# A change to a kernel

A Trainium2 kernel in raw Bass. Each change is traced through the code before it is run; then its result is given, and at the end why.

## The inputs

From the reference program:

~~~python
D_MODEL = 1024
BATCH = 1
SEQ = 1024
DEPTH = 2
DEC_BATCH = 1
DEC_SEQ = 64
PAST_LEN = 256
CHUNK = 64
N_MIXERS = 2
N_LRU_LAYERS = (DEPTH + 1) // 2
N_RWKV_LAYERS = DEPTH // 2
LRU_WIDTH = D_MODEL
LRU_BLOCKS = 8
LRU_BLOCK_DIM = LRU_WIDTH // LRU_BLOCKS
LRU_CONV = 4
LRU_C = 8.0
RWKV_HEAD = 64
RWKV_HEADS = D_MODEL // RWKV_HEAD
DECAY_LORA = 64
AAA_LORA = 64
GATE_LORA = 128
D_FF = 3 * D_MODEL
FFN_CONV = 3
RMS_EPS = 1e-6
GN_EPS = 64e-5
kernel_name = 'hybrid_rglru_rwkv7_convffn_stream_step'
~~~

The reference program's inputs, by name, type and shape:

~~~text
x_prompt: float32 [1, 1024, 1024]
x_sample: float32 [1, 64, 1024]
state_lru_conv: float32 [1, 1, 3, 1024]
state_lru_h: float32 [1, 1, 1024]
state_rwkv_shift: float32 [1, 1, 1024]
state_rwkv_wkv: float32 [1, 1, 16, 64, 64]
state_ffn_conv: float32 [2, 1, 2, 6144]
norm_mix: float32 [2, 1024]
norm_ffn: float32 [2, 1024]
norm_final: float32 [1024]
lru_w_x: float32 [1, 1024, 1024]
lru_b_x: float32 [1, 1024]
lru_w_y: float32 [1, 1024, 1024]
lru_b_y: float32 [1, 1024]
lru_conv_w: float32 [1, 4, 1024]
lru_conv_b: float32 [1, 1024]
lru_ga_w: float32 [1, 8, 128, 128]
lru_ga_b: float32 [1, 8, 128]
lru_gx_w: float32 [1, 8, 128, 128]
lru_gx_b: float32 [1, 8, 128]
lru_lambda: float32 [1, 1024]
lru_w_out: float32 [1, 1024, 1024]
lru_b_out: float32 [1, 1024]
rw_mu: float32 [1, 6, 1024]
rw_w_r: float32 [1, 1024, 1024]
rw_w_k: float32 [1, 1024, 1024]
rw_w_v: float32 [1, 1024, 1024]
rw_w_o: float32 [1, 1024, 1024]
rw_w0: float32 [1, 1024]
rw_w1: float32 [1, 1024, 64]
rw_w2: float32 [1, 64, 1024]
rw_a0: float32 [1, 1024]
rw_a1: float32 [1, 1024, 64]
rw_a2: float32 [1, 64, 1024]
rw_g1: float32 [1, 1024, 128]
rw_g2: float32 [1, 128, 1024]
rw_k_k: float32 [1, 1024]
rw_k_a: float32 [1, 1024]
rw_r_k: float32 [1, 16, 64]
rw_ln_w: float32 [1, 1024]
rw_ln_b: float32 [1, 1024]
ffn_w_up: float32 [2, 1024, 6144]
ffn_conv_w: float32 [2, 3, 6144]
ffn_conv_b: float32 [2, 6144]
ffn_w_down: float32 [2, 3072, 1024]
~~~

## The kernel

This version passes the check below. Parts that the changes do not touch are left out, as marked.

~~~python
from contextlib import ExitStack
import numpy as np
import concourse.bass as bass
from concourse import mybir
ALU = mybir.AluOpType
ACT = mybir.ActivationFunctionType
F32 = mybir.dt.float32
F32R = mybir.dt.float32r
P = 128
D = 1024
KT = D // P
SEQ, DEC = 1024, 64
GAP = 4
SAMPLE = SEQ + GAP
COLS = SAMPLE + DEC
HIST = SAMPLE - 1
CH = 3
CW = COLS // CH
PAD = 4
ROW = PAD + COLS
# ... lines 21 to 34 left out
RMS_EPS, GN_EPS = 1e-6, 64e-5
# ... lines 36 to 42 left out
N_TILES = N_LRU + 2 * N_FFN + N_PROJ + N_OUT
# ... lines 44 to 48 left out
C_ONES, C_BD, C_MG = 0, 128, 256
C_LV = 384
# ... lines 51 to 54 left out
class Tally:
# ... lines 56 to 58 left out
    def at(self, name, n):
        unit = 16 if name.startswith("dma_") else 1
        n += name in PRIMED
        assert n > 0, name
        per = self.per.get(name, 0) if self.turn is not None else 0
        return self.sems[name], self.turn * (unit * per) + unit * n if per else unit * n
    def next(self, name, k=1):
        self.n[name] = self.n.get(name, 0) + k
        return self.at(name, self.n[name])
    def own(self):
        return self.at(self.latest, self.n[self.latest])
    def made(self, name, n=None):
        self.n[name] = self.n.get(name, 0) + 1 if n is None else n
        self.latest = name
        return self.sems[name], 16 if name.startswith("dma_") else 1
    def enter(self, turn, per):
        self.turn, self.per, self.start = turn, per, dict(self.n)
    def leave(self, turns):
        for k, v in self.n.items():
            got = v - self.start.get(k, 0)
            if k in ("taken0", "taken1"):
                self.n[k] += self.per.get(k, 0) * (turns - 1)
                continue
            assert got in (0, self.per.get(k, 0)), (self.eng, k, got)
            if got:
                self.n[k] = self.start.get(k, 0) + got * turns
        self.turn, self.per = None, {}
FFN_TURN = dict(w_lo=12, w_hi=12, dma_w0=6, dma_w1=6, conv=8, hist=8, kept=8, tap=16, gelu=4, p_full=4, p_hi=4,
                p_lo=4, dma_fp0=1, dma_fp1=1, dma_fs0=1, dma_fs1=1, acc_ready=24, taken0=12, taken1=12)
FFN_TURNS = (STEPS - 2) // 2
# ... lines 89 to 102 stand in the diff
    return both + ALONE if name == "h_lo1" else both
W_FFN1 = N_LRU
SPILLS = [11, 10, 11]
SLOTS = 4
# ... lines 107 to 112 left out
def build(nc, io):
    ctx = ExitStack()
    with ctx:
        base = -(-nc.sbuf_base // 64) * 64
        def at(name, shape, offset, dt=F32):
            return nc.alloc_sbuf_tensor_at(name, [P] + shape, dt, offset=base + offset)
# ... lines 119 to 122 left out
        t_at = p_at + KT * ROW * 4
        w_at = t_at + 8 * ROW * 4
        c_at = w_at + 24576
        X = at("X", [KT, COLS], x_at)
        HH = at("HH", [KT, COLS], h_at, F32R)
        HL = at("HL", [KT, COLS], l_at, F32R)
# ... lines 129 to 132 left out
        HF = at("HF", [KT, ROW], p_at)
        T = at("T", [8, ROW], t_at)
        TR = at("TR", [8, ROW], t_at, F32R)
# ... lines 136 to 139 left out
        CO = at("CO", [C_LV], o); o += C_LV * 4
        V = at("V", [NV], o); o += NV * 4
        DV = at("DV", [14, KT], o); o += 14 * KT * 4
        GW = [at(f"GW{s}", [2, P], o + 1024 * s) for s in range(2)]; o += 2048
# ... lines 144 to 148 left out
        SR = at("SR", [ROW], o); o += ROW * 4
# ... lines 150 to 188 left out
        SE = [at(f"SE{s}", [CHUNK], o + 256 * s) for s in range(2)]; o += 512
        SS = [at(f"SS{s}", [CHUNK], o + 256 * s) for s in range(2)]; o += 512
        SIN = at("SIN", [CHUNK], o); o += 256
        assert o <= c_at, (o, c_at)
# ... lines 193 to 203 stand in the diff
            s_bon k_bonus k_tv k_vt k_g k_gm k_tb k_bkt k_l0 k_nm k_nti k_nsq k_bx k_lm k_bm k_mb k_mc k_mtc k_om
            k_ra k_rae k_w k_we k_sae k_rp k_rt k_pp k_q k_ch k_s k_y k_ys
            s_mean k_cent k_csq s_var k_gln k_grs k_pn k_pt k_padd k_out""".split()
        sems = {n: ctx.enter_context(nc.semaphore(n)) for n in names}
        def vec(name, k):
            c = VAT[name] + k
            return V[:, c:c + 1]
        ONES, MG = CO[:, 0:P], CO[:, C_MG:C_MG + P]
        HALF = [slice(0, CHUNK), slice(CHUNK, P)]
        scr, scrm = io["scratch"], io["scratch_m"]
        def flat(t):
            return t[:, :, :].rearrange("p n c -> p (n c)")
        def lora_row(i):
# ... lines 217 to 222 stand in the diff
            w = COLS - SEQ
            return t[:, SEQ - w:COLS].rearrange("p (s c) -> p s c", s=2)[:, :, w - keep:w]
        def chunks(t):
            return t.rearrange("p (n c) -> p n c", c=CHUNK)
# ... lines 227 to 233 left out
        def _(sp):
            t = Tally(sp, sems)
            def weight(n, turn=None):
                s = n % 2
                if n >= 2:
                    sp.wait_ge(*t.at("w_lo", n - 1))
                src = io["weights"][n] if turn is None else pick(io["weights"], turn * 12, n)
                sp.dma_start(RAW[s][:, :, :].rearrange("p k c -> p (k c)"), src).then_inc(*t.made(f"dma_w{s}"))
            for j, name in enumerate(PRIMED):
                sp.dma_start(PRIME[:, j, :], io["consts"][:, 0:2]).then_inc(sems[name], 16)
            sp.dma_start(V[:, :], io["vectors"]).then_inc(*t.made("dma_const"))
            sp.dma_start(CO[:, :], io["consts"][:, 0:C_LV]).then_inc(*t.made("dma_const"))
            for k in range(KT):
                sp.dma_start(X[:, k, :], io["xT"][k]).then_inc(*t.made(f"dma_x{k}"))
            weight(0)
            weight(1)
            for q, tile in enumerate((PP, PQ)):
# ... lines 251 to 262 left out
            def ffn(layer, first, convs):
                def step(s, tiles, turn=None):
                    b = s % 2
                    if s:
                        sp.wait_ge(*t.at("conv", convs + 4 * (s - 1)))
                    src = io["ffn_vec"][layer, s] if turn is None else pick(io["ffn_vec"][layer], turn * 2, s)
                    sp.dma_start(FP[b][:, :, :], src).then_inc(*t.made(f"dma_fp{b}"))
                    if s >= 1:
                        keep(s - 1, turn)
                    for q in tiles:
                        weight(q, turn)
                def keep(s, turn=None):
                    sp.wait_ge(*t.next("kept", 4))
                    dst = io["ffn_state"][layer, s] if turn is None else pick(io["ffn_state"][layer], turn * 2, s)
                    sp.dma_start(dst, FS[s % 2][:, :, :, :]).then_inc(*t.made(f"dma_fs{s % 2}"))
                t.n["kept"] = convs_kept[layer]
                w = first + 2
                step(0, range(w, w + 4))
                w += 4
                with sp.Fori(0, FFN_TURNS) as turn:
                    t.enter(turn, FFN_TURN)
                    step(1, range(w, w + 6), turn)
                    step(2, range(w + 6, w + 12), turn)
                    t.leave(FFN_TURNS)
                w += 12 * FFN_TURNS
                step(STEPS - 1, range(w, w + 6))
                keep(STEPS - 1)
                for q in range(w + 6, w + 8):
                    if q < N_TILES:
                        weight(q)
# ... lines 293 to 308 left out
            sp.wait_ge(*t.at("acc_ready", M_OUT - 1))
# ... lines 310 to 316 left out
            sp.wait_ge(*t.at("acc_ready", M_OUT))
# ... lines 318 to 359 left out
            for k in range(4, KT):
                sp.wait_ge(*t.at("h_lo1", lows("h_lo1", 6 * KT) + k - 3))
# ... lines 362 to 368 left out
            ffn(1, W_FFN2, KT + 2 * FT)
            for k in range(KT):
                sp.wait_ge(*t.at("h_full", H_FINAL + k + 1))
                sp.dma_start(io["yT"][k], HF[:, k, PAD:ROW]).then_inc(*t.made(f"dma_y{k % 2}"))
# ... lines 373 to 376 left out
        def _(act):
            t = Tally(act, sems)
            def run(out, in_, func, event, bias=0.0, scale=1.0, n=None, own=True):
                if own and t.latest:
                    act.wait_ge(*t.own())
                act.activation(out, in_, func, bias=bias, scale=scale).then_inc(*t.made(event, n))
            def w_hi(n, ready):
                if n >= N_TILES:
                    return
                act.wait_ge(*t.next(f"dma_w{n % 2}"))
                if ready:
                    act.wait_ge(*t.at("acc_ready", ready))
                run(WH[n % 2][:, :, :], RAW[n % 2][:, :, :], ACT.Copy, "w_hi")
# ... lines 390 to 405 stand in the diff
                if weights in ("both", "two"):
# ... lines 407 to 412 stand in the diff
                run(HH[:, k, :], T[:, 4 + k % 4 if row is None else row, 0:COLS], ACT.Copy, "h_hi")
            act.wait_ge(*t.at("dma_const", 2))
            lam = V[:, VAT["lam"]:VAT["lam"] + KT]
            run(DV[:, 6, :], lam, ACT.Abs, "absv")
            run(DV[:, 6, :], DV[:, 6, :], ACT.Exp, "absv", scale=-1.0)
            run(DV[:, 7, :], lam, ACT.Relu, "absv", scale=-1.0)
            norm(0, lambda k: act.wait_ge(*t.at(f"dma_x{k}", 1)), 0, "both")
            for k in range(KT):
                h_hi(k)
            UB = T[:, 0, PAD:ROW]
            R, I, S, Q = (T[:, r, 0:COLS] for r in (4, 5, 6, 7))
            m, n = M_LRU, 0
            def gates(m, f):
                evacuate(m, row3(R), ACT.Sigmoid, bias=vec("ga_b", f))
                evacuate(m + 1, row3(I), ACT.Sigmoid, bias=vec("gx_b", f))
                if f == 0:
                    act.wait_ge(*t.next("vprep"))
                run(Q, R, ACT.Tanh, "tan", scale=DV[:, 8, f:f + 1])
                run(R, R, ACT.Exp, "tan", scale=DV[:, 12, f:f + 1])
# ... lines 432 to 434 left out
            def p_hi(slot, src):
                act.wait_ge(*t.next("p_full"))
                run(PH[:, slot, :], src, ACT.Copy, "p_hi")
            for g in range(LRU_GROUPS):
                f = 2 * g
                slot = 2 * (g % 2)
                if g:
                    act.wait_ge(*t.at("conv", f))
                evacuate(m, row3(UB), ACT.Identity, bias=vec("b_x", f))
                w_hi(n + 2, m + 1)
                if g:
                    p_hi(3 - slot, S)
                act.wait_ge(*t.at("conv", f + 1))
                evacuate(m + 1, row3(UB), ACT.Identity, bias=vec("b_x", f + 1))
                w_hi(n + 3, m + 2)
                evacuate(m + 2, row3(T[:, 2, 0:COLS]), ACT.Gelu_apprx_tanh, bias=vec("b_y", f))
                w_hi(n + 4, m + 3)
                gates(m + 3, f)
                evacuate(m + 5, row3(T[:, 3, 0:COLS]), ACT.Gelu_apprx_tanh, bias=vec("b_y", f + 1))
                w_hi(n + 5, m + 6)
# ... lines 455 to 457 left out
                if g:
                    w_hi(n + 2, m + 4)
                    w_hi(n + 3, m + 8)
# ... lines 461 to 463 left out
            t.n["conv"] = KT
            assert (m, n) == (M_N1, W_FFN1)
            def added(m0):
                return lambda k: act.wait_ge(*t.at(f"taken{(m0 + k) % 2}", (m0 + k) // 2 + 1))
            def ffn(m, n):
# ... lines 469 to 481 stand in the diff
                def down(m, n):
                    w_hi(n, m + 4)
                    w_hi(n + 1, m + 8)
                    return m + KT, n + 2
                m, n = step(0, m, n)
                with act.Fori(0, FFN_TURNS) as turn:
                    if t.latest:
                        act.wait_ge(*t.own())
                    t.enter(turn, FFN_TURN)
                    a, b = m, n
                    for s in (1, 2):
                        a, b = step(s, a, b)
                        a, b = down(a, b)
                    t.leave(FFN_TURNS)
                m, n = m + 24 * FFN_TURNS, n + 12 * FFN_TURNS
# ... lines 497 to 505 stand in the diff
            def added_and_shift(k):
                if k in (1, 3):
                    act.wait_ge(*t.next("mu_w"))
                    run(TR[:, 6 + k // 2, 0:D], T[:, k // 2, 0:D], ACT.Copy, "sh_hi")
                plus(k)
            norm(m, added_and_shift, n, "two")
# ... lines 512 to 514 left out
            def mix_half():
                nonlocal halves
                if halves < len(MIXES) * KT:
                    j, k = MIXES[halves // KT], halves % KT
                    name = "h_lo1" if k % 2 else "h_lo"
# ... lines 520 to 523 left out
                    elif k == 0:
                        for name in ("h_lo", "h_lo1"):
# ... lines 526 to 528 left out
                    run(T[:, mix_row(halves), 0:COLS], HF[:, k, PAD:ROW], ACT.Copy, "mixhalf", scale=DV[:, j, k:k + 1])
                    halves += 1
            def mix_hi(m, k):
                nonlocal mixed
                if k < KT - 1:
                    act.wait_ge(*t.next("h_used"))
                else:
                    act.wait_ge(*t.at("acc_ready", m + 1))
                h_hi(k, row=mix_row(mixed))
# ... lines 538 to 562 left out
            def spill(m, j, f, func, bias=0.0):
                nonlocal spills
                b = spills % 3
                row = SR[:, 0:COLS] if b == 2 else HF[:, 4, 0:COLS] if spills > 26 and b == 0 else T[:, 6 + b, 0:COLS]
# ... lines 567 to 571 left out
                act.dma_start(scr[j, f], row).then_inc(*t.made(f"dma_spill{b}"))
# ... lines 573 to 578 left out
            for f in range(KT):
# ... lines 580 to 588 left out
                act.wait_ge(*t.at(f"taken{(m + 1) % 2}", (m + 1) // 2 + 1))
# ... lines 590 to 629 left out
            def interval(job):
# ... lines 631 to 731 left out
                if job == JOBS:
                    w_hi(W_OUT, M_OUT)
# ... lines 734 to 761 left out
            rows_in(4, 5)
            act.wait_ge(*t.at("k_out", JOBS))
            act.wait_ge(*t.at("dma_state", 2 * KT))
# ... lines 765 to 773 stand in the diff
        @block.gpsimd
        def _(pool):
            t = Tally(pool, sems)
            def rest(out, full, hi, wait, event):
# ... lines 778 to 780 left out
                pool.tensor_tensor(out, full, hi, ALU.subtract).then_inc(*t.made(event))
            n = 0
            def w_lo(k=1):
                nonlocal n
                for _ in range(k):
                    if n < N_TILES:
                        s = n % 2
                        rest(WL[s][:, :, :], RAW[s][:, :, :], WH[s][:, :, :], "w_hi", "w_lo")
                        n += 1
            def h_lo(k, row=None):
                if k % 2:
                    t.n["h_hi"] += 1
                else:
                    rest(HL[:, k, :], T[:, 4 + k % 4 if row is None else row, 0:COLS], HH[:, k, :], "h_hi", "h_lo")
            def p_lo(slot, full):
                rest(PL[:, slot, :], full, PH[:, slot, :], "p_hi", "p_lo")
            w_lo(2)
            t.n["h_hi"] = KT
            S = T[:, 6, 0:COLS]
            for g in range(LRU_GROUPS):
                slot = 2 * (g % 2)
                w_lo()
                if g:
                    p_lo(3 - slot, S)
                w_lo(3)
                p_lo(slot, S)
                if g:
                    w_lo(2)
            p_lo(slot + 1, S)
            w_lo(2)
            def ffn():
                nonlocal n
                def step(s):
                    for j in range(2):
                        w_lo(2)
                        p_lo(2 * (s % 2) + j, T[:, 2 + 2 * j, 0:COLS])
                step(0)
                with pool.Fori(0, FFN_TURNS) as turn:
                    if t.latest:
                        pool.wait_ge(*t.own())
                    t.enter(turn, FFN_TURN)
                    for s in (1, 2):
                        step(s)
                        w_lo(2)
                    t.leave(FFN_TURNS)
                n += 12 * (FFN_TURNS - 1)
                step(STEPS - 1)
                w_lo(2)
# ... lines 829 to 833 left out
            pool.wait_ge(*t.at("conv", KT + 2 * FT))
            for q, parts in ((0, ((1, 0, CHUNK), (4, CHUNK, P))), (1, ((5, 0, P),))):
                pool.wait_ge(*t.at(f"dma_w{q}", W_PROJ // 2 + 1))
                for j, a, z in parts:
# ... lines 838 to 840 left out
                    pool.tensor_tensor(by_mu(T[:, q, 0:D])[:, :, a:z], RAW[q][:, :, a:z], mu, ALU.mult).then_inc(*t.made("mu_part"))
                pool.wait_ge(*t.own())
                pool.tensor_tensor(RAW[q][:, :, :], RAW[q][:, :, :], by_mu(T[:, q, 0:D]), ALU.subtract).then_inc(*t.made("mu_w"))
# ... lines 844 to 863 left out
            def tt(out, x, y, op, event, own=True):
                if own and t.latest:
                    pool.wait_ge(*t.own())
                pool.tensor_tensor(out, x, y, op).then_inc(*t.made(event))
            def interval(job):
# ... lines 869 to 914 left out
                def normed():
# ... lines 916 to 948 left out
        def _(pe):
            t = Tally(pe, sems)
            def split_product(m, blocks, last=None):
                acc = ACC[m % 2]
                if m >= 2:
                    pe.wait_ge(*t.at(f"taken{m % 2}", m // 2))
                for i, (wh, wl, xh, xl, before, after) in enumerate(blocks):
                    if before:
                        before()
                    for q, (a, b) in enumerate(((wh, xh), (wh, xl), (wl, xh))):
                        for j in range(CH):
                            mm = pe.matmul(acc[:, j, :], a, b[:, j * CW:(j + 1) * CW],
                                           start=(i == 0 and q == 0), stop=(i == len(blocks) - 1 and q == 2))
                    if after:
                        mm.then_inc(*t.made(after))
                mm.then_inc(*t.made("acc_ready"))
            def up(m, n, fresh=False, release=False, alone=False):
                s = n % 2
                pe.wait_ge(*t.next("w_lo"))
                split_product(m, [(WH[s][:, k, :], WL[s][:, k, :], HH[:, k, :], HL[:, k, :],
                                   (lambda k=k: pe.wait_ge(*t.next("h_lo1" if k % 2 or alone else "h_lo"))) if fresh else None,
                                   "h_used" if release and k < KT - 1 else None) for k in range(KT)])
            def up_two(m, n, row):
                for q in range(2):
                    pe.wait_ge(*t.next("w_lo"))
                    if m + q >= 2:
                        pe.wait_ge(*t.at(f"taken{(m + q) % 2}", (m + q) // 2))
                for k in range(KT):
                    pe.wait_ge(*t.at("h_hi", row + k + 1))
                    for q in range(2):
                        w, acc = (n + q) % 2, ACC[(m + q) % 2]
                        for i, (a, b) in enumerate(((WH[w], HH), (WL[w], HH), (WH[w], HL))):
                            if q == 0 and i == 2:
                                pe.wait_ge(*t.next("h_lo1"))
                            for j in range(CH):
                                mm = pe.matmul(acc[:, j, :], a[:, k, :], b[:, k, j * CW:(j + 1) * CW],
                                               start=(k == 0 and i == 0), stop=(k == KT - 1 and i == 2))
                        if k == KT - 1:
                            mm.then_inc(*t.made("acc_ready"))
            def down(m, n, s):
                pe.wait_ge(*t.next("p_lo", 2))
                for d in range(KT):
                    if d % 4 == 0:
                        pe.wait_ge(*t.next("w_lo"))
# ... lines 993 to 997 left out
            def norm(m):
                if m >= 2:
                    pe.wait_ge(*t.at(f"taken{m % 2}", m // 2))
                pe.wait_ge(*t.next("summed", KT - 2))
                for j in range(CH):
                    pe.matmul(ACC[m % 2][:, j, :], ONES, T[:, 3, j * CW:(j + 1) * CW], start=True, stop=False)
                pe.wait_ge(*t.next("squared", KT))
# ... lines 1005 to 1010 stand in the diff
            U = [T[:, 1, 0:COLS], SR[:, 0:COLS]]
            def gates(m, f):
                pe.wait_ge(*t.next("conv"))
                pe.wait_ge(*t.next(f"dma_gw{f % 2}"))
                for q in range(2):
                    if m + q >= 2:
                        pe.wait_ge(*t.at(f"taken{(m + q) % 2}", (m + q) // 2))
                    for j in range(CH):
                        mm = pe.matmul(ACC[(m + q) % 2][:, j, :], GW[f % 2][:, q, :], U[f % 2][:, j * CW:(j + 1) * CW],
                                       start=True, stop=True)
                    mm.then_inc(*t.made("acc_ready"))
            for g in range(LRU_GROUPS):
                if g == 0:
                    up_two(m, n, 0)
                for q in range(2 if g == 0 else 0, 3):
                    up(m + q, n + q)
                gates(m + 3, 2 * g)
                up(m + 5, n + 3)
                gates(m + 6, 2 * g + 1)
                m, n = m + 8, n + 4
# ... lines 1031 to 1044 stand in the diff
                    m, n = step(m, n)
                    m, n = down(m, n, s - 1)
# ... lines 1047 to 1053 stand in the diff
                pe.wait_ge(*t.next("w_lo"))
                pe.wait_ge(*t.next("sh_lo"))
                pe.wait_ge(*t.at(f"taken{(m + q) % 2}", (m + q) // 2))
            for k, q in [(k, q) for k in range(KT - 2) for q in range(2)] + [(k, q) for q in range(2) for k in (KT - 2, KT - 1)]:
                    pe.wait_ge(*t.at("h_hi", 2 * KT + k + 1))
                    acc = ACC[(m + q) % 2]
                    s, sh, sl = (n + q) % 2, TR[:, 6 + q, k * P:(k + 1) * P], TR[:, q, k * P:(k + 1) * P]
                    for i, (w, x, c) in enumerate(((WH[s][:, k, :], HS, 2), (WL[s][:, k, :], HS, 2), (sh, HS, 1), (sl, HS, 1),
                                                   (WH[s][:, k, :], HSL, 2), (sh, HSL, 1))):
                        if q == 0 and i == 4:
                            pe.wait_ge(*t.next("h_lo1"))
                        for j in range(CH):
                            mm = pe.matmul(acc[:, j, :], w, x[:, k, j * CW + c:(j + 1) * CW + c],
                                           start=(k == 0 and i == 0), stop=(k == KT - 1 and i == 5))
                    if k == KT - 1:
                        mm.then_inc(*t.made("acc_ready"))
                    if q == 1 and k < KT - 1:
                        mm.then_inc(*t.made("h_used"))
            m, n = m + 2, n + 2
            up(m, n, fresh=True)
            m, n = m + 1, n + 1
            s = n % 2
            pe.wait_ge(*t.next("w_lo"))
            pe.wait_ge(*t.next("lora_lo"))
            for f in range(KT):
                for q in range(2):
                    pe.wait_ge(*t.at(f"taken{(m + q) % 2}", (m + q) // 2))
                for i, (w, r) in enumerate(((WH[s], 0), (WH[s], 1), (WL[s], 0))):
                    for j in range(CH):
                        for q in range(2):
                            mm = pe.matmul(ACC[(m + q) % 2][:, j, :], w[HALF[q], f, :], TR[HALF[q], r, j * CW:(j + 1) * CW],
                                           start=(i == 0), stop=(i == 2))
                            if i == 2 and j == CH - 1:
                                mm.then_inc(*t.made("acc_ready"))
# ... lines 1088 to 1090 left out
            pe.wait_ge(*t.next("w_lo"))
# ... lines 1092 to 1102 left out
            pe.wait_ge(*t.at("taken0", (M_OUT + 1) // 2))
            pe.wait_ge(*t.at("taken1", M_OUT // 2))
            bank2 = None
            def interval(job):
# ... lines 1107 to 1122 left out
                def mul(out, lhsT, rhs, event=None, first=True):
                    mm = pe.matmul(out, lhsT, rhs, start=first, stop=True, skip_group_check=True)
                    if event:
                        mm.then_inc(*t.made(event))
                def tile(bank, h, i, w=CHUNK):
                    return PS[HALF[h], bank, i * w:(i + 1) * w]
                def sums(src, event, reader, count):
# ... lines 1130 to 1262 left out
                def key_turn():
# ... lines 1264 to 1266 left out
                    for i in range(pa, pz):
                        for h in range(HEADS):
                            mm = pe.transpose(PS[:, 3 + h, (i - pa) * CHUNK:(i - pa + 1) * CHUNK],
                                              BK[HALF[h], i, h:h + 2, :].rearrange("p s c -> p (s c)"), IST[HALF[h], :])
                            if i == pz - 1:
                                mm.then_inc(*t.made("k_tb"))
# ... lines 1273 to 1313 left out
                grow(5)
            for job in range(-3, JOBS + 1):
                interval(job)
# ... lines 1317 to 1327 stand in the diff
        def _(dve):
            t = Tally(dve, sems)
            def tt(out, a, b, op, event, n=None, own=True):
                if own and t.latest:
                    dve.wait_ge(*t.own())
                dve.tensor_tensor(out, a, b, op).then_inc(*t.made(event, n))
# ... lines 1334 to 1337 left out
            def stt(out, a, s, b, op1, op2, event, n=None, own=True):
                if own and t.latest:
                    dve.wait_ge(*t.own())
                dve.scalar_tensor_tensor(out=out, in0=a, scalar=s, in1=b, op0=op1, op1=op2).then_inc(*t.made(event, n))
# ... lines 1342 to 1349 left out
            def add_squares(k):
                dve.wait_ge(*t.next("squared", 2 if k == 1 else 1))
                tt(T[:, 3, 0:COLS], T[:, 3, 0:COLS], T[:, 4 + k % 2, 0:COLS], ALU.add, "summed")
            def h_lo(q, row=None):
# ... lines 1354 to 1359 stand in the diff
                    stt(T[:, 4 + k % 4, 0:COLS], X[:, k, :], vec(name, k), T[:, 2, 0:COLS], ALU.mult, ALU.mult, "h_full")
                    if k:
                        h_lo(at + k - 1)
                h_lo(at + KT - 1)
            def conv(src, out, taps, bias, between=None):
                last = len(taps) - 1
                ts(out, src[:, PAD:ROW], taps[last], bias, ALU.mult, ALU.add, "tap")
                for j in range(last - 1, -1, -1):
                    back = last - j
                    if between is not None:
                        take(between + back - 1, back - 1)
                    stt(out, src[:, PAD - back:ROW - back], taps[j], out, ALU.mult, ALU.add, "tap" if j else "conv")
            def take(m, d, bias=None):
                dve.wait_ge(*t.at("acc_ready", m + 1))
                x = row3(X[:, d, :])
                if bias is None:
                    tt(x, ACC[m % 2], x, ALU.add, f"taken{m % 2}", m // 2 + 1)
                else:
                    stt(x, ACC[m % 2], bias, x, ALU.add, ALU.add, f"taken{m % 2}", m // 2 + 1)
            def take_all(m, last, bias=False, first=0):
                for d in range(first, KT):
                    take(m + d, d, vec("b_out", d) if bias else None)
                    if last and d >= 2:
                        add_squares(d - 1)
                if last:
                    t.n["squared"] += 1
            dve.wait_ge(*t.at("dma_const", 2))
            fill(T[:, 0:2, 0:PAD], 0.0, "pads")
            ts(DV[:, 0:6, :].rearrange("p a b -> p (a b)"), V[:, VAT["mu0"]:VAT["mu0"] + 6 * KT], -1.0, 1.0, ALU.mult, ALU.add, "pads")
            dve.wait_ge(*t.next("absv", 3))
            E_, Z_, W_, A_ = DV[:, 6, :], DV[:, 9, :], DV[:, 10, :], DV[:, 11, :]
            ts(Z_, E_, 2.0, None, ALU.add, ALU.bypass, "pads")
            if t.latest:
                dve.wait_ge(*t.own())
            dve.reciprocal(Z_, Z_).then_inc(*t.made("pads"))
            tt(Z_, Z_, E_, ALU.mult, "pads")
# ... lines 1396 to 1407 left out
            UB, U = T[:, 0, :], [T[:, 1, 0:COLS], SR[:, 0:COLS]]
            R, I, S, Q = (T[:, r, 0:COLS] for r in (4, 5, 6, 7))
            def lru_conv(m, f):
                dve.wait_ge(*t.at(f"taken{m % 2}", m // 2 + 1))
                for j in range(3):
                    copy(UB[:, PAD + HIST - 2 + j:PAD + HIST - 1 + j], vec(f"lc{j}", f), "hist")
                copy(ST[:, f, 0:6].rearrange("p (s c) -> p s c", s=2), tails(UB[:, PAD:], 3), "kept")
                conv(UB, U[f % 2], [vec(f"cw{j}", f) for j in range(4)], vec("cb", f))
            def drive(m, f):
                dve.wait_ge(*t.at(f"taken{(m + 1) % 2}", (m + 1) // 2 + 1))
                tt(I, I, U[f % 2], ALU.mult, "post")
            def scale(f):
                dve.wait_ge(*t.next("root"))
                stt(S, R, 1.0, S, ALU.add, ALU.mult, "post")
                tt(S, S, I, ALU.mult, "post")
            def run_on(f):
                fill(R[:, HIST:SAMPLE], 0.0, "post")
                copy(S[:, HIST:SAMPLE], vec("h0", f), "post")
                if t.latest:
                    dve.wait_ge(*t.own())
                dve.tensor_tensor_scan(Q, R, S, 0.0, ALU.mult, ALU.add).then_inc(*t.made("post"))
            def gated(f):
                copy(ST[:, f, 6:8].rearrange("p (s c) -> p s c", s=2), tails(Q, 1), "kept")
                tt(S, Q, T[:, 2 + f % 2, 0:COLS], ALU.mult, "p_full")
            m = M_LRU
            for g in range(LRU_GROUPS):
# ... lines 1434 to 1437 left out
                scale(f)
# ... lines 1439 to 1441 left out
                steps = [scale, run_on, gated]
# ... lines 1443 to 1446 left out
                else:
                    for d in range(KT):
                        take(m + d, d, vec("b_out", d) if g == 1 else None)
# ... lines 1450 to 1460 stand in the diff
                    dve.wait_ge(*t.next(f"dma_fp{b}"))
                    if s or stored:
                        dve.wait_ge(*t.at(f"dma_fs{b}", stored + s // 2))
                    for j in range(2):
                        gate, val = T[:, 2 + 2 * j, 0:COLS], T[:, 3 + 2 * j, 0:COLS]
                        dve.wait_ge(*t.at("p_lo", t.n.get("p_full", 0) - 1))
# ... lines 1467 to 1473 stand in the diff
                                 m + 1 if s and j and q else None)
                            m += 1
                        if s and j:
                            take(m + 2, 2)
                        dve.wait_ge(*t.next("gelu"))
                        tt(gate, gate, val, ALU.mult, "p_full")
                    return m
                m = step(0, m)
                with dve.Fori(0, FFN_TURNS) as turn:
                    if t.latest:
                        dve.wait_ge(*t.own())
                    t.enter(turn, FFN_TURN)
                    a = m
                    for s in (1, 2):
                        a = step(s, a)
                        take_all(a, False, first=3)
                        a += KT
                    t.leave(FFN_TURNS)
                m += 24 * FFN_TURNS
                m = step(STEPS - 1, m)
                take_all(m, False, first=3)
                m += KT
                take_all(m, True)
                return m + KT
            m = ffn(m, 0)
            def rest_of(k):
                dve.wait_ge(*t.at("h_hi", 2 * KT + k + 1))
                tt(HSL[:, k, :], HF[:, k, PAD - 2:ROW], HS[:, k, :], ALU.subtract, "h_lo1")
            dve.wait_ge(*t.next("rstd"))
            fill(HF[:, :, PAD - 2:PAD], 0.0, "hf")
            for k in range(KT):
                stt(HF[:, k, PAD:ROW], X[:, k, :], vec("mix1", k), T[:, 2, 0:COLS], ALU.mult, ALU.mult, "hf")
                copy(HF[:, k, PAD + HIST:PAD + SAMPLE], vec("shift", k), "hf")
# ... lines 1507 to 1511 left out
            for i, (j, k) in enumerate((j, k) for j in MIXES for k in range(KT)):
# ... lines 1513 to 1523 left out
                if i == KT - 1:
                    for f in range(KT):
# ... lines 1526 to 1530 left out
                        dve.wait_ge(*t.at("acc_ready", mq + 1))
                        dve.wait_ge(*t.own())
                        dve.tensor_copy(row3(lora_row(q)), ACC[mq % 2]).then_inc(*t.made(f"taken{mq % 2}", mq // 2 + 1))
# ... lines 1534 to 1538 left out
            def interval(job):
# ... lines 1540 to 1579 left out
                def scan():
                    if has_p:
                        dve.wait_ge(*t.next(f"dma_in{pb}", 10 if pb == NB - 1 else 5))
                        dve.tensor_tensor_scan(Z1[:, lo:hi], SCAN[:, 0:hi - lo], LW[:, lo:hi], 0.0,
                                               ALU.mult, ALU.add).then_inc(*t.made("k_scan"))
# ... lines 1585 to 1676 left out
            interval(JOBS)
            fill(T[:, 0:2, 0:PAD], 0.0, "pads")
            for k in range(KT):
                h_lo(6 * KT + k)
# ... lines 1681 to 1690 stand in the diff
                stt(HF[:, k, PAD:ROW], X[:, k, :], vec("final", k), T[:, 2, 0:COLS], ALU.mult, ALU.mult, "h_full")
INPUTS = dict(weights=(N_TILES, P, D), vectors=(P, NV), consts=(P, C_END), xT=(KT, P, COLS), gates=(KT, P, 2, P),
              ffn_vec=(2, STEPS, P, 4, 6), pair_vec=(2, KT, P, 4), wkv=(KT, P, CHUNK))
OUTPUTS = dict(yT=(KT, P, COLS), small=(P, KT, 10), ffn_state=(2, STEPS, P, 4, 2, 2), wkv_out=(2, KT, P, CHUNK))
# ... lines 1695 to 1707 left out
    upto, before = s[:, None] <= s[None, :], s[:, None] < s[None, :]
# ... lines 1709 to 1720 left out
def layout(a):
    f = lambda name: np.asarray(a[name])
    up, dn = f("ffn_w_up"), f("ffn_w_down")
# ... lines 1724 to 1730 left out
    def ffn(layer):
        out = []
        for s in range(STEPS + 1):
            if s < STEPS:
                for q in (2 * s, FT + 2 * s, 2 * s + 1, FT + 2 * s + 1):
                    out.append(up_tile(up[layer], q))
            if s:
                out += down_tiles(dn[layer], s - 1)
        return out
# ... lines 1740 to 1747 left out
    weights = np.stack(tiles).reshape(N_TILES, P, D)
    col = lambda v: np.asarray(v).reshape(KT, P).T
    conv, mu = f("lru_conv_w")[0], f("rw_mu")[0]
# ... lines 1751 to 1767 left out
    return dict(weights=weights, vectors=vectors, consts=constants(), xT=xT.reshape(KT, P, COLS), gates=gates,
                ffn_vec=v, pair_vec=pair, wkv=wkv)
# ... lines 1770 to 1789 left out
~~~

## The check

Each version is built for the chip and then run in the instruction-level simulator with its race detector on. The run must end, and the outputs must be finite and agree with the reference within bounds. A version can fail by a data race, a semaphore race, a deadlock, NaN or inf, wrong values, a read of memory that it has not written, or a refusal by the build. The simulator fills memory that was never written with NaN and refuses most reads of bytes that still belong to an earlier tile.

## Change 1, to the kernel above

~~~diff
--- before.py
+++ after.py
@@ -89,14 +89,14 @@
 MIXES = [0, 2, 3]
 M_LRU = 1
 M_N1 = M_LRU + 4 * KT + LRU_GROUPS * KT
-M_FFN1 = M_N1 + 1
+M_FFN1 = M_N1
 M_N2 = M_FFN1 + 2 * FT + STEPS * KT
 M_PROJ = M_N2 + 1
 M_OUT = M_PROJ + 2 + 6 * KT
 M_N3 = M_OUT + KT
-M_FFN2 = M_N3 + 1
+M_FFN2 = M_N3
 M_N4 = M_FFN2 + 2 * FT + STEPS * KT
-H_FINAL = 6 * KT
+H_FINAL = 4 * KT
 ALONE = 3 * KT
 def lows(name, rows):
     both = (rows - ALONE) // 2
@@ -193,11 +193,14 @@
         PS = ctx.enter_context(nc.psum_tensor("PS", [P, 8, 512], F32))
         ACC = [PS[:, 0:3, 0:CW], PS[:, 3:6, 0:CW]]
         PAIR = PS[:, 3:5, :].rearrange("p b c -> p (b c)")
+        def sum_parts(m):
+            spare = 3 * (m % 2) + 2
+            return [(PS[:, spare, CW:CW + COLS - 1024], 1024, COLS), (PS[:, 6, :], 0, 512), (PS[:, 7, :], 512, 1024)]
         names = """dma_w0 dma_w1 dma_const dma_x0 dma_x1 dma_x2 dma_x3 dma_x4 dma_x5 dma_x6 dma_x7 dma_gw0 dma_gw1 dma_fp0 dma_fp1 dma_fs0 dma_fs1
             dma_spill0 dma_spill1 dma_spill2 dma_lr0 dma_lr1 dma_lr2 dma_lr3 dma_lr4 dma_in0 dma_in1 dma_in2 dma_pq0 dma_pq1 dma_pq2 dma_pair dma_sin dma_const2 dma_state
             dma_m0 dma_m1 dma_m2 dma_load0 dma_load1 dma_load2 dma_load3
             dma_y0 dma_y1 dma_st
-            w_hi w_lo acc_ready taken0 taken1 pads vprep absv hist kept tap conv gelu squared primed summed rstd
+            w_hi w_lo acc_ready taken0 taken1 pads vprep absv hist kept tap conv gelu squared primed summed normed root_ln rstd
             h_full h_hi h_lo h_lo1 h_used mixhalf hf p_full p_hi p_lo tan root post
             lora lora_hi lora_lo lr_sig mu_w sh_hi sh_lo mu_part m_clear
             k_kk k_sq s_kk k_max k_ln k_rn k_scan k_ones k_ez2 k_ez1 k_arr k_ar k_ka k_k2 k_prep k_kn k_bk1 k_b k_bk k_bkh k_eye k_n1 k_ra0
@@ -217,6 +220,7 @@
             return SR[:, 0:COLS] if i % 5 == 3 else T[:, (4, 5, 7, 0, 6)[i % 5], 0:COLS]
         def mix_row(i):
             return 2 + i % 4 if i < KT else i % KT % 6
+        RS = T[:, 6, 0:COLS]
         def row3(t):
             return t.rearrange("p (j c) -> p j c", j=CH)
         def tails(t, keep):
@@ -390,16 +394,17 @@
             def evacuate(m, out, func, bias=0.0, scale=1.0):
                 act.wait_ge(*t.at("acc_ready", m + 1))
                 run(out, ACC[m % 2], func, f"taken{m % 2}", bias, scale, m // 2 + 1)
+            sums = 0
             def norm(m, source, n=None, weights=None):
+                nonlocal sums
                 for k in range(KT):
                     if weights == "two" and k == KT // 2:
                         w_hi(n, m - KT // 2)
-                    if weights == "each":
-                        w_hi(n + k, m - KT + k + 1)
                     source(k)
                     if k >= 3:
-                        act.wait_ge(*t.at("summed", t.n.get("squared", 0) // KT * (KT - 2) + k - 2))
+                        act.wait_ge(*t.at("summed", sums + k - 2))
                     run(T[:, 3 if k == 0 else 4 + k % 2, 0:COLS], X[:, k, :], ACT.Square, "squared")
+                sums += KT - 2
                 run(DV[:, 13, 0:1], CO[:, 0:1], ACT.Ln, "primed")
                 if weights == "both":
                     w_hi(n, 0)
@@ -407,6 +412,16 @@
                     w_hi(n + 1, m)
                 evacuate(m, row3(T[:, 2, 0:COLS]), ACT.Ln, bias=RMS_EPS, scale=1.0 / D)
                 run(T[:, 2, 0:COLS], T[:, 2, 0:COLS], ACT.Exp, "rstd", scale=-0.5)
+            def scaled_hi(k, name):
+                run(HH[:, k, :], X[:, k, :], ACT.Copy, "h_hi", scale=vec(name, k))
+            def inverse_root(m):
+                nonlocal sums
+                sums += KT - 1
+                act.wait_ge(*t.next("normed"))
+                run(RS[:, 1024:COLS], sum_parts(m + 1)[0][0], ACT.Ln, "root_ln", bias=RMS_EPS, scale=1.0 / D)
+                act.wait_ge(*t.next("normed"))
+                run(RS[:, 0:1024], PS[:, 6:8, :].rearrange("p b c -> p (b c)"), ACT.Ln, "root_ln", bias=RMS_EPS, scale=1.0 / D, own=False)
+                run(RS, RS, ACT.Exp, "rstd", scale=-0.5)
             def h_hi(k, source="h_full", row=None):
                 if source:
                     act.wait_ge(*t.next(source))
@@ -469,13 +484,15 @@
                 def step(s, m, n):
                     for j in range(2):
                         gate = T[:, 2 + 2 * j, 0:COLS]
-                        evacuate(m, row3(T[:, 0, PAD:ROW]), ACT.Copy)
+                        if s == 0 and j == 0:
+                            run(DV[:, 13, 0:1], CO[:, 0:1], ACT.Ln, "primed")
                         w_hi(n, m + 1)
+                        if s == 0 and j == 0:
+                            inverse_root(m)
                         act.wait_ge(*t.next("conv"))
                         run(gate, gate, ACT.Gelu_apprx_tanh, "gelu")
-                        evacuate(m + 1, row3(T[:, 1, PAD:ROW]), ACT.Copy)
                         w_hi(n + 1, m + 2)
-                        act.wait_ge(*t.next("conv"))
+                        t.n["conv"] += 1
                         p_hi(2 * (s % 2) + j, gate)
                         m, n = m + 2, n + 2
                     return m, n
@@ -497,9 +514,14 @@
                 m, n = step(STEPS - 1, m, n)
                 m, n = down(m, n)
                 return m + KT, n
-            norm(m, added(m - KT), n, "two")
+            ready = added(m - KT)
             for k in range(KT):
-                h_hi(k)
+                if k == KT // 2 + 1:
+                    w_hi(n, m - KT // 2)
+                ready(k)
+                run(T[:, k, 0:COLS], X[:, k, :], ACT.Square, "squared")
+                scaled_hi(k, "ffn0")
+            w_hi(n + 1, m)
             m, n = ffn(M_FFN1, n + 2)
             assert (m, n) == (M_N2, W_PROJ)
             plus = added(m - KT)
@@ -765,9 +787,18 @@
             w_hi(W_OUT + 1, M_OUT)
             rows_in(6, 7)
             m, n = M_OUT + KT, W_OUT + 2
-            norm(m, added(m - KT), n, "each")
+            ready = added(m - KT)
             for k in range(KT):
-                h_hi(k)
+                w_hi(n + k, m - KT + k + 1)
+                ready(k)
+                if k >= 3:
+                    act.wait_ge(*t.at("summed", sums + k - 2))
+                run(T[:, 3 if k == 0 else 4 + k % 2, 0:COLS], X[:, k, :], ACT.Square, "squared")
+                if k == KT - 2:
+                    for r in range(KT - 1):
+                        act.wait_ge(*t.next("h_used"))
+                        scaled_hi(r, "ffn1")
+            scaled_hi(KT - 1, "ffn1")
             m, n = ffn(M_FFN2, n + KT)
             assert (m, n) == (M_N4, N_TILES)
             norm(m, added(m - KT))
@@ -1005,6 +1036,15 @@
                 for j in range(CH):
                     mm = pe.matmul(ACC[m % 2][:, j, :], ONES, T[:, 5, j * CW:(j + 1) * CW], start=False, stop=True)
                 mm.then_inc(*t.made("acc_ready"))
+            def sums_of_squares(m):
+                pe.wait_ge(*t.next("summed", KT - 1))
+                t.n["squared"] += KT
+                for i, (out, a, z) in enumerate(sum_parts(m)):
+                    mm = pe.matmul(out, ONES, T[:, 3, a:z], start=True, stop=True, skip_group_check=True)
+                    if i != 1:
+                        mm.then_inc(*t.made("normed"))
+                pe.wait_ge(*t.next("root_ln"))
+                t.n["root_ln"] += 1
             pe.wait_ge(*t.at("dma_const", 2))
             norm(0)
             m, n = M_LRU, 0
@@ -1031,14 +1071,12 @@
                 if g:
                     m, n = down(m, n, g - 1)
             m, n = down(m, n, LRU_GROUPS - 1)
-            norm(m)
-            m += 1
-            def ffn(m, n, row):
+            def ffn(m, n):
                 def step(m, n, fresh=False):
-                    if fresh:
-                        up_two(m, n, row)
-                    for q in range(2 if fresh else 0, 4):
-                        up(m + q, n + q)
+                    for q in range(4):
+                        up(m + q, n + q, fresh=fresh and q == 0, alone=True)
+                        if fresh and q == 0:
+                            sums_of_squares(m + 1)
                     return m + 4, n + 4
                 m, n = step(m, n, fresh=True)
                 for s in range(1, STEPS - 1):
@@ -1047,7 +1085,7 @@
                 m, n = step(m, n)
                 m, n = down(m, n, STEPS - 2)
                 return down(m, n, STEPS - 1)
-            m, n = ffn(m, n, KT)
+            m, n = ffn(m, n)
             norm(m)
             m += 1
             for q in range(2):
@@ -1317,11 +1355,9 @@
             for name, n_ in (("k_gln", JOBS), ("k_s", KT * NCH), ("k_ys", JOBS), ("k_rt", JOBS), ("k_pp", JOBS)):
                 pe.wait_ge(*t.at(name, n_))
             for f in range(KT):
-                up(m, n, fresh=(f == 0), alone=True)
+                up(m, n, fresh=(f == 0), alone=True, release=(f == KT - 1))
                 m, n = m + 1, n + 1
-            norm(m)
-            m += 1
-            m, n = ffn(m, n, 7 * KT)
+            m, n = ffn(m, n)
             norm(m)
             assert (m, n) == (M_N4, N_TILES)
         @block.vector
@@ -1354,6 +1390,10 @@
                 dve.wait_ge(*t.at("h_hi", q + 1))
                 k = q % KT
                 tt(HL[:, k, :], T[:, 4 + k % 4 if row is None else row, 0:COLS], HH[:, k, :], ALU.subtract, "h_lo1")
+            def scaled_lo(q, name):
+                dve.wait_ge(*t.at("h_hi", q + 1))
+                k = q % KT
+                stt(HL[:, k, :], X[:, k, :], vec(name, k), HH[:, k, :], ALU.mult, ALU.subtract, "h_lo1")
             def h_rows(name, at):
                 dve.wait_ge(*t.next("rstd"))
                 for k in range(KT):
@@ -1450,11 +1490,23 @@
                         if 1 <= d <= 3:
                             steps[d - 1](f + 1)
                     m += KT
-            take_all(m, True)
+            def sum_row(k):
+                dve.wait_ge(*t.at("squared", KT + max(k, 3) + 1))
+                tt(T[:, 3, 0:COLS], T[:, 3, 0:COLS], T[:, k, 0:COLS], ALU.add, "summed")
+            for d in range(KT):
+                take(m + d, d)
+                if d:
+                    scaled_lo(KT + d - 1, "ffn0")
+                if d in (4, 6):
+                    sum_row(d // 2 - 2)
+            for k in (2, 4):
+                sum_row(k)
+            scaled_lo(2 * KT - 1, "ffn0")
+            for k in (5, 6, 7):
+                sum_row(k)
+            t.n["squared"] += KT
             m += KT
             fill(T[:, 0:2, 0:PAD], 0.0, "pads")
-            h_rows("ffn0", KT)
-            m += 1
             def ffn(m, stored):
                 def step(s, m):
                     b = s % 2
@@ -1467,7 +1519,10 @@
                         for q, out in ((0, gate), (1, val)):
                             v = FP[b][:, 2 * j + q, :]
                             ub = T[:, q, :]
-                            dve.wait_ge(*t.at(f"taken{m % 2}", m // 2 + 1))
+                            if s == 0 and j == 0 and q == 0:
+                                dve.wait_ge(*t.next("rstd"))
+                            dve.wait_ge(*t.at("acc_ready", m + 1))
+                            tt(row3(ub[:, PAD:ROW]), ACC[m % 2], row3(RS), ALU.mult, f"taken{m % 2}", m // 2 + 1)
                             copy(ub[:, PAD + HIST - 1:PAD + SAMPLE], v[:, 4:6], "hist")
                             copy(FS[b][:, 2 * j + q, :, :], tails(ub[:, PAD:], 2), "kept")
                             conv(ub, out, [v[:, c:c + 1] for c in range(3)], v[:, 3:4],
@@ -1681,10 +1736,17 @@
             for b in range(NB):
                 dve.wait_ge(*t.at(f"dma_m{b}", KT))
             m = M_OUT
-            take_all(m, True)
+            for d in range(KT - 1):
+                take(m + d, d)
+                if d >= 2:
+                    add_squares(d - 1)
+            for r in range(KT - 1):
+                scaled_lo(7 * KT + r, "ffn1")
+            add_squares(KT - 2)
+            take(m + KT - 1, KT - 1)
+            scaled_lo(8 * KT - 1, "ffn1")
+            add_squares(KT - 1)
             m += KT
-            h_rows("ffn1", 7 * KT)
-            m += 1
             m = ffn(m, FFN_TURNS + 1)
             dve.wait_ge(*t.next("rstd"))
             for k in range(KT):
~~~

### Trace

1. The diff, in order.
- `M_FFN1 = M_N1`, `M_FFN2 = M_N3`, `H_FINAL = 4 * KT`: product numbers and the `h_full` total.
- `sum_parts`: spare columns of bank 2 or 5, plus banks 6 and 7. New semaphores `normed` and `root_ln`. `RS` is T row 6.
- ScalarE: `sums` counter, `scaled_hi`, `inverse_root`, no evacuations in `ffn`, new loops before both ffn calls.
- TensorE: `sums_of_squares`, `up` in place of `up_two`, `release` on the last output product.
- VectorE: `scaled_lo`, `sum_row`, multiply by `RS` out of ACC, new take order.

2. Product numbers. With FT=24, STEPS=12 and LRU_GROUPS=4, M_N1 = 65 = M_FFN1, M_N2 = 65+48+96 = 209, M_PROJ = 210, M_OUT = 260. The removed norm loses its `acc_ready` on TensorE, its evacuation on ScalarE and its `m += 1` on all three engines. The parity of later products flips. `taken0` at (260+1)//2 = 130 covers evens 0..258 and `taken1` at 130 covers odds 1..259, so those waits remain exact. The printed ACC uses go by `m % 2`; the bank use inside the left-out interval lines follows those two waits.

3. PSUM shape. CW=364 and COLS-1024=68, so the spare part is columns 364..431 of a 512-column bank. The other outputs are exactly 512 fp32 each. The ACT read `PS[:, 6:8, :]` is 1024 contiguous elements. Each matmul stays in one bank.

4. Does a `start=True` sum in bank 2 or 5 hurt a live product? In ffn0 `sums_of_squares(66)` uses bank 2, in ACC[0]. Its last product is 64, the final take. The PE waits `summed` for KT-1=7 more; the last `sum_row(7)` follows `take(m+7, 7)` on VectorE, so the bank is free. Product 65 sits in banks 3..5. The Trainium skill's PSUM page says `first_mm` clears bits only, over one bank; product 66 begins afterwards with its own start. In ffn1 `add_squares(KT - 1)` likewise follows the last take.

5. Can ScalarE read the spare bank while product 66 writes it? `pe.wait_ge(*t.next("root_ln"))` holds the PE until the first Ln finishes. `t.n["root_ln"] += 1` skips the second, so the next call waits for 3, matching two increments per call. `normed` rises after part 0 and part 2; the second wait covers both bank 6 and bank 7, as matmuls complete in program order. The large read uses banks 6 and 7, which `up` never writes. That closes the collision.

6. Sum counts. Norm 0 makes 6 `summed`, ffn0 makes rows 0,1,2,4,5,6,7 = 7 onto row 3, and the next norm makes 6, total 19. ScalarE's `sums` is 6, 13, 19. In ffn1, k=3 waits 20, which is `add_squares(1)`; VectorE does k=1..5, then 6, then 7: 7 sums and 2+6=8 `squared`. PE waits 6, 13, 19, 26. For ffn0, `sum_row(0)` waits squared 8+4=12, so squares 0..3 exist; `sum_row(7)` waits 16. VectorE's later `t.n["squared"] += KT` leaves the following norm at 16.

7. Are T rows 0..7 free for ffn0's squares? ScalarE waits `ready(k)`, a final-down take. That take follows the LRU steps on VectorE, and the final down followed PE's `p_lo` wait, so the pool's read of `S` in row 6 is over. The squares overwrite the pads of rows 0 and 1; `fill(T[:, 0:2, 0:PAD], 0.0, "pads")` still comes after the sums. No pad damage survives.

8. HH and HL in ffn0. Earlier readers are LRU up products, before the last down on the PE. `scaled_hi(k)` waits take k, and `scaled_lo(8+k)` waits `h_hi` 9+k. `up(fresh, alone=True)` waits eight `h_lo1`, which eight `scaled_lo` make. The removed waits on `h_hi` are implied by `h_lo1`. Copy with a vector scale is already used by `mixhalf`; `scaled_lo` has only SBUF operands starting at partition 0.

9. HH and HL in ffn1. Could new rows overwrite those of the last output product? `release=(f == KT - 1)` makes seven `h_used`, each on the last matmul of block k, and ScalarE waits one per row. Row 7 follows `w_hi(n + 7, m)`, which waits `acc_ready` for all output products. VectorE waits `h_hi` 57..64, consistent with 56 earlier rows. The cumulative count of earlier `h_used` rests partly on left-out lines; the printed lines show no mismatch.

10. Deadlock in that order? At k=6 ScalarE needs take 6 and product 6; VectorE reaches take 6 without `h_hi`. Product 7 needs take 5 and weight W_OUT+7, split at k=5. ScalarE writes rows 0..6, VectorE completes their lows, adds square 6, then takes 7, and only afterwards does ScalarE need `ready(7)`. No cycle. In ffn0 VectorE's wait at d=6 for row 5 needs `w_hi(n, 61)`, which needs product 60, that is d=3: already reachable.

11. ffn start. ScalarE: `w_hi(n, m+1)` waits product 65 alone, then `inverse_root`. PE has weight n+1 from `w_hi(n + 1, m)` and resumes at `root_ln`. VectorE waits `rstd`, multiplies product 65, convolves, and ScalarE's Gelu proceeds. Weights for down are split before the `p_hi` that depends on fused takes, so the loop does not close on itself.

12. Middle turn. VectorE takes four products in each of two steps plus 16 down products: 24, matching `taken0=12`, `taken1=12` and `acc_ready=24`. ScalarE counts conv 2 per j, 8 in all, and w_hi 12. The assertions in `leave` hold. `rstd` is waited only at s=0, outside the Fori.

13. `RS` lifetime. Gates and values use rows 2..5 and ub rows 0..1, so row 6 remains intact. The next writer is `sh_hi` at k=1, after take 0 of the final down, itself after every RS multiply. Row 3, still an operand of the sums, is rewritten only after `rstd`, hence after `normed` 2. In ffn1 `RS` is written after the output rows' readers and all takes.

14. ub is now written by VectorE itself: `tt` waits its own latest event, then hist overwrites two columns. The tt has one PSUM input and one SBUF input, which is legal. Scaling before the history copy leaves the stored state normalised, as required. The per-column factor commutes with the up product, and gap columns give a finite root through RMS_EPS.

15. Output tail: `h_full` loses 16 increments, and 48-16=32 = 4*KT agrees with `H_FINAL`.

16. Forecast: no fault follows from the printed lines. The riskiest access is ScalarE's read of the spare columns in a bank that the next product writes, closed by `pe.wait_ge(*t.next("root_ln"))`. The remaining doubt is the `h_used` total and bank parity in left-out lines. A pass is expected.

Verdict before the run: it passes the check (chance of passing: 82 in 100).

### Result

The version passed the check. It also gave the right result on a Trainium2 chip.

## Why change 1 passed

A near version failed with a data race:

~~~text
PsumBankConflict: PSUM bank conflict (core 0): Activation READ(PS) and the earlier PE WRITE(PS) both use PSUM bank 2, partitions 0-31, and nothing orders them: the earlier instruction is PE instruction #1875 and engine Activation is only synchronized with PE instructions through #1857.
Prior Instruction I-7099 :  PE Matmult out=[dt.float32@PS_set+1024:[[4096, 128], [1, 364]]] in=[dt.float32r@HH_50_set+1820:[[8736, 128], [1, 364]], dt.float32r@WL1_64_set+128:[[1024, 128], [1, 128]]] start_tensor_calc=False stop_tensor_calc=False tile_size=(128, 128) tile_position=(0, 0) 
[cut]
~~~

From that version to this one (the hunks that bear on the fault; one other is left out):

~~~diff
--- before.py
+++ after.py
@@ -196,5 +196,5 @@
         def sum_parts(m):
             spare = 3 * (m % 2) + 2
-            return [(PS[:, 6, :], 0, 512), (PS[:, 7, :], 512, 1024), (PS[:, spare, CW:CW + COLS - 1024], 1024, COLS)]
+            return [(PS[:, spare, CW:CW + COLS - 1024], 1024, COLS), (PS[:, 6, :], 0, 512), (PS[:, 7, :], 512, 1024)]
         names = """dma_w0 dma_w1 dma_const dma_x0 dma_x1 dma_x2 dma_x3 dma_x4 dma_x5 dma_x6 dma_x7 dma_gw0 dma_gw1 dma_fp0 dma_fp1 dma_fs0 dma_fs1
             dma_spill0 dma_spill1 dma_spill2 dma_lr0 dma_lr1 dma_lr2 dma_lr3 dma_lr4 dma_in0 dma_in1 dma_in2 dma_pq0 dma_pq1 dma_pq2 dma_pair dma_sin dma_const2 dma_state
@@ -418,9 +418,8 @@
                 nonlocal sums
                 sums += KT - 1
-                run(DV[:, 13, 0:1], CO[:, 0:1], ACT.Ln, "primed")
                 act.wait_ge(*t.next("normed"))
-                parts = sum_parts(m + 1)
-                run(RS[:, 0:1024], PS[:, 6:8, :].rearrange("p b c -> p (b c)"), ACT.Ln, "root_ln", bias=RMS_EPS, scale=1.0 / D)
-                run(RS[:, 1024:COLS], parts[2][0], ACT.Ln, "root_ln", bias=RMS_EPS, scale=1.0 / D, own=False)
+                run(RS[:, 1024:COLS], sum_parts(m + 1)[0][0], ACT.Ln, "root_ln", bias=RMS_EPS, scale=1.0 / D)
+                act.wait_ge(*t.next("normed"))
+                run(RS[:, 0:1024], PS[:, 6:8, :].rearrange("p b c -> p (b c)"), ACT.Ln, "root_ln", bias=RMS_EPS, scale=1.0 / D, own=False)
                 run(RS, RS, ACT.Exp, "rstd", scale=-0.5)
             def h_hi(k, source="h_full", row=None):
@@ -1039,7 +1040,10 @@
                 pe.wait_ge(*t.next("summed", KT - 1))
                 t.n["squared"] += KT
-                for out, a, z in sum_parts(m):
+                for i, (out, a, z) in enumerate(sum_parts(m)):
                     mm = pe.matmul(out, ONES, T[:, 3, a:z], start=True, stop=True, skip_group_check=True)
-                mm.then_inc(*t.made("normed"))
+                    if i != 1:
+                        mm.then_inc(*t.made("normed"))
+                pe.wait_ge(*t.next("root_ln"))
+                t.n["root_ln"] += 1
             pe.wait_ge(*t.at("dma_const", 2))
             norm(0)
~~~

The riskiest place is the spare 68 columns. `sum_parts(66)` puts them in bank 2, the bank that product 66 writes next for its third chunk `j = 2`. A PE write and an Activation read in one bank and quadrant collide even at disjoint columns; the Trainium skill's PSUM page states this rule, and the message applies it.

`pe.wait_ge(*t.next("root_ln"))` holds PE after the sums until the Ln of the spare part has completed. That Ln needs only the first `normed`, made by the first of the three sums. The later Ln reads banks 6 and 7, which no `up` writes, so `t.n["root_ln"] += 1` may skip it. The next call therefore waits for 3, in step with two increments per call.

The near version made one `normed` after all three sums and had no PE wait on `root_ln`. Its message names an Activation read of PS against PE #1875, which writes at `PS_set+1024`, that is bank 2, from `WL1` with HH block 1, chunk 2. #1857 is the last PE instruction that Activation is synchronized with. The 18 after it fit two blocks of nine matmuls of product 66. The reading instruction is not printed in full. Of the two Ln reads that follow the sums, only that of the spare part is in bank 2; the other reads banks 6 and 7. In ffn1 the spare part is in bank 5 for product 269, under the same wait.

The trace in hindsight. The forecast was right. Step 2 has two slips that change no conclusion. ScalarE had no `m += 1` to lose, since it takes its product numbers from `M_FFN1` and `M_FFN2`. The parity flips only for products 65 to 267: with the second norm removed as well, products from `M_FFN2` = 268 on are shifted by two and keep their parity. Step 5 decided it: it asks whether the spare bank can be read while product 66 writes it, and closes this with the `root_ln` wait and the count 1, then 3. Recounted and agreeing: products 65, 209, 260; sums 6, 13, 19, 26; `h_hi` 57 to 64; `h_full` 32. Step 9 rests partly on left-out lines for earlier `h_used`, and step 2 for bank use inside the intervals. The pass settles both doubts for the simulator, and the correct result on the chip speaks for that run.

To carry over. When a small matmul result is parked in unused columns of an accumulator bank, check that the next product in that bank waits for the reader's completion, because disjoint columns do not separate accesses to one bank and quadrant.
